# A change to a kernel

A Trainium2 kernel in raw Bass. Each change is traced through the code before it is run; then its result is given, and at the end why.

## The inputs

From the reference program:

~~~python
D_MODEL = 1024
BATCH = 1
SEQ = 256
DEPTH = 1
N_BRANCH = 4
BRANCH_WIDTH = 512
RWKV_HEADS = 8
RWKV_HEAD_DIM = BRANCH_WIDTH // RWKV_HEADS
RWKV_DECAY_RANK = 64
RWKV_ICL_RANK = 64
RWKV_VALUE_RANK = 32
RWKV_GATE_RANK = 128
RWKV_LNX_EPS = 64e-5
HGRN_HEADS = 4
HGRN_HEAD_DIM = BRANCH_WIDTH // HGRN_HEADS
MLSTM_HEADS = 4
MLSTM_HEAD_DIM = BRANCH_WIDTH // MLSTM_HEADS
CHUNK = 64
LRU_BLOCKS = 8
LRU_BLOCK_DIM = BRANCH_WIDTH // LRU_BLOCKS
LRU_C = 8.0
CONV_WIDTH = 4
N_EXPERTS = 32
TOP_K = 4
D_EXPERT = 1024
SWIGLU_LIMIT = 7.0
SWIGLU_ALPHA = 1.702
EXPERT_BLOCK = 128
D_PLE = 256
LN_EPS = 1e-5
NORM_EPS = 1e-6
DEEPNORM_ALPHA = (2 * DEPTH) ** 0.25
DEEPNORM_BETA = (8 * DEPTH) ** -0.25
RWKV_SPLITS = (BRANCH_WIDTH, BRANCH_WIDTH, BRANCH_WIDTH, RWKV_DECAY_RANK, RWKV_ICL_RANK, RWKV_GATE_RANK)
RWKV_COLS = 3 * BRANCH_WIDTH + RWKV_DECAY_RANK + RWKV_ICL_RANK + RWKV_GATE_RANK
HGRN_COLS = 4 * BRANCH_WIDTH
MLSTM_COLS = 4 * BRANCH_WIDTH + 2 * MLSTM_HEADS
def setup_inputs(seed=0):
    out = dict(first_inputs(seed))
    for name, value in second_inputs(seed + 1).items():
        if name != "x":
            out[name + "_2"] = value
    return out
def setup_inputs(seed=0):
    import zlib
    import numpy as np
    out = dict(_drawn_inputs(seed))
    spreads = {}
    factors = {'rwkv_w2': 4.174,
     'rwkv_a0': 3.367,
     'rwkv_k_k': 3.4,
     'rwkv_k_a': 3.491,
     'rwkv_lnx_g': 4.004,
     'rwkv_lnx_b': 6.003,
     'hgrn_norm_w': 3.9,
     'mlstm_conv_b': 5.312,
     'mlstm_i_bias': 200.0,
     'mlstm_norm_w': 3.444,
     'lru_bx': 22.247,
     'lru_ba': 37.956,
     'router_b': 2.779,
     'expert_b_gu': 8.0,
     'expert_b_down': 6.397,
     'ln2_b': 2.947,
     'norm_g_2': 3.534,
     'b_ada_2': 8.0,
     'pool_scale_2': 2.982}
    for name, (base, spread) in spreads.items():
        noise = np.random.default_rng([zlib.crc32(name.encode()), seed]).standard_normal(out[name].shape)
        drawn = base * np.exp(spread * noise) if base else spread * noise
        out[name] = jnp.asarray(drawn.astype(out[name].dtype))
    for name, factor in factors.items():
        out[name] = (out[name] * factor).astype(out[name].dtype)
    return out
~~~

## The kernel

This version passes the check below. Parts that the changes do not touch are left out, as marked.

~~~python
import numpy as np
import concourse.bass as bass
from concourse import mybir
from contextlib import ExitStack
F32 = mybir.dt.float32
I32 = mybir.dt.int32
ALU = mybir.AluOpType
ACT = mybir.ActivationFunctionType
AX = mybir.AxisListType
P = 128
T = 256
TT = T // P
D = 1024
KD = D // P
W = 512
# ... lines 16 to 21 left out
EXPERTS = 32
CAP = 64
GU = 2 * D
# ... lines 25 to 28 left out
def _place():
    at = 0
    for name, n in (("ident", 128), ("headsum", 128), ("level", 7 * 128), ("strict64", 64), ("upper64", 64), ("eye64", 64),
# ... lines 32 to 38 left out
def constants():
# ... lines 40 to 44 left out
    put("ident", s == t)
# ... lines 46 to 55 left out
    put("eye32", s % EXPERTS == np.arange(EXPERTS)[None, :])
# ... lines 57 to 89 left out
UNITS = (["D xr", "D gate", "C q", "ada 0", "C k", "ada 1", "C if", "C v", "ada 2", "C o", "ada 3", "B f", "B q",
          "B i", "B g", "G D 0", "G D 1", "Wb D", "A r", "A k", "A v", "A x", "G C 0", "G C 1", "Wb C", "G B 0", "G B 1", "Wb B",
          "G A 0", "G A 1", "Wb A", "out 0", "out 1", "pp"])
# ... lines 93 to 96 left out
PROJ = (["D xr 0", "D xr 1", "D gate 0", "D gate 1", "C q 0", "C q 1", "ada rows 0", "C k 0", "C k 1", "ada rows 1", "C if",
# ... lines 98 to 103 left out
        + ["pT"] + [f"pp {i}" for i in range(4)]
# ... lines 105 to 135 left out
def unit_no(name):
    return UNITS.index(name)
def unit2_no(name):
    return UNITS2.index(name)
# ... lines 140 to 143 left out
def build(nc, ins, consts, outs):
    stack = ExitStack()
    with stack:
        arena = stack.enter_context(nc.sbuf_tensor("arena", [P, ARENA], F32))
# ... lines 148 to 151 left out
        def sig(name):
            if name not in signals:
                signals[name] = stack.enter_context(nc.semaphore(name.replace(" ", "_")))
            return signals[name]
        def room(at, *shape):
            n = int(np.prod(shape))
            v = arena[:, at:at + n]
            if len(shape) == 2:
                v = v.rearrange("p (a b) -> p a b", b=shape[1])
            if len(shape) == 3:
                v = v.rearrange("p (a b c) -> p a b c", b=shape[1], c=shape[2])
            return v
        def over(v, n):
            return v.unsqueeze(len(v.shape)).to_broadcast(list(v.shape) + [n])
# ... lines 166 to 187 left out
        assert LOW + 11790 <= RING, (LOW, RING)
        def c(name, lo=0, hi=None):
            a, n = CONST[name]
            return CO[:, a + lo:a + (n if hi is None else hi)]
        def pv(name, lo=0, hi=None):
            a, n = VEC[name]
            return PV[:, a + lo:a + (n if hi is None else hi)]
        ident = c("ident")
# ... lines 196 to 206 left out
        assert at <= HIGH + 3 * UNIT
# ... lines 208 to 222 left out
        assert at <= RING
# ... lines 224 to 239 left out
        assert at <= HIGH + 3 * UNIT
# ... lines 241 to 247 left out
        assert sl[7] + 1024 <= RING
# ... lines 249 to 268 left out
        ESEL = room(at, CAP)[0:2 * EXPERTS]; at += CAP
        RW = room(at, KD, EXPERTS); at += KD * EXPERTS
        RB = room(at, EXPERTS); at += EXPERTS
        (lg, above, tie, cum, ex, sel, gates_, rank, tmp_r) = (room(at + 64 * n, TT, EXPERTS) for n in range(9)); at += 9 * 64
        mx8 = room(at, TT, 8); at += 16
        few = room(at, 8, TT); at += 16
        load = room(at, EXPERTS); at += EXPERTS
        top = room(at, 4); at += 4
        total = room(at, 1).bitcast(I32); at += 4
        BD = room(at, D)[0:EXPERTS]; at += D
        GTT = room(at, T)[0:EXPERTS]; at += T
        BGU = room(at, D)[0:2 * EXPERTS]; at += D
# ... lines 281 to 285 left out
        XG = room(at, 4, 2, CAP); at += 512
        XR = room(at, W); at += W
        PICK = room(at, TT, CAP); at += TT * CAP
        PICKW = room(at, TT, P); at += TT * P
        PTW = room(at, T); at += T
        mixv = room(at, TT, D)
        GH = room(at, W); at += W
        UH = room(at, W); at += W
        SGH = room(at, W); at += W
        CB2 = room(at, KD, 32); at += KD * 32
        SEL2 = room(at, 1); at += 1
        ADAROW2 = room(at, 2, W); at += 2 * W
        ADAW2 = [room(HIGH, KD, W), room(HIGH + UNIT, KD, W)]
        assert at <= RING, (at, RING)
# ... lines 300 to 307 stand in the diff
        RELB = room(at, 24)[0:32]; at += 24
        HOT = room(at, BKT)[0:32]; at += BKT
        TAB = room(at, BKT)[0:24]; at += BKT
        assert at <= LOW
        at = SMALLS
        G8 = room(at, P)[0:8]; at += P
        st2 = room(at, 2, 12); mv2 = room(at + 24, 2, 2); rs2 = room(at + 28, 2); ss2 = room(at + 30, 2)
        rs3 = room(at + 32, 2); ss3 = room(at + 60, 2, 3)
        den = room(at + 44, 2, 4); nmax = room(at + 52, 2, 4)
        st1 = room(at + 66, 2, 12); mv1 = room(at + 90, 2, 2); rs1 = room(at + 94, 2)
        assert at + 96 <= RING
# ... lines 319 to 331 left out
        assert at <= SMALLS
# ... lines 333 to 338 left out
        assert at <= HIGH + 3 * UNIT
# ... lines 340 to 353 left out
        def ring(n):
            return RING + (n % 3) * UNIT
        w_in = ins["w_in_first"]
        def unit_source(name):
# ... lines 358 to 369 left out
            if name.startswith("Wb"):
                return ins["w_branch"][0, "ABCD".index(name[-1])].rearrange("(k p) n -> p k n", p=P), (KW, D)
            half = int(name[-1]) if name != "pp" else 0
            if name.startswith("ada"):
                return ins["w_ada_2"][0, :, half * W:half * W + W].rearrange("(k p) n -> p k n", p=P), (KD, W)
            if name == "pp":
                return ins["ple_proj_w"][0].rearrange("(k p) n -> p k n", p=P), (TT, D)
            return ins["w_out"][0, :, half * W:half * W + W].rearrange("(k p) n -> p k n", p=P), (KD, W)
        def weights(name):
            return room(ring(unit_no(name)), *unit_source(name)[1])
        def unit2_source(name):
            if name.startswith("Wb2"):
                src = ins["w_attn_br_2" if name[-1] == "a" else "w_pool_br_2"][0]
                return src.rearrange("(k p) n -> p k n", p=P), (KW, D)
            if name.startswith("out2"):
                half = int(name[-1])
# ... lines 386 to 392 stand in the diff
            if name.startswith("out2"):
                return sig("small_full"), small_no(f"mix2 {2 + 2 * int(name[-1])}") + 1
            if name.startswith("g2"):
# ... lines 396 to 405 stand in the diff
        named = dict(XT=XT, x1=x1, MERGED=MERGED, YA=YT["A"], YB=YT["B"], YC=YT["C"], YD=YT["D"])
        def unit_used(name):
            if name.startswith("Wb"):
                return sig("small_full"), small_no(f"{name} 3") + 1
            if name.startswith("out"):
                return sig("small_full"), small_no(f"mix {2 + int(name[-1])}") + 1
            if name.startswith("ada"):
                return sig("proj_full"), proj_no(f"ada rows {name[-1]}") + 1
            if name == "pp":
                return sig("proj_full"), proj_no("pp 3") + 1
            if name in ("C if", "A x"):
                return sig("proj_full"), proj_no(name) + 1
            if name.startswith("G"):
                return sig("proj_full"), proj_no(f"{name[:-1]}{2 * int(name[-1]) + 1}") + 1
            return sig("proj_full"), proj_no(f"{name} 1") + 1
# ... lines 421 to 428 stand in the diff
                    sp.wait_ge(*unit_used(UNITS[n - 3]))
                src, _ = unit_source(name)
                if n == 0:
                    sp.dma_start(weights(name)[:, :, 0:T], src[:, :, 0:T]).then_inc(sig("first_half"), 16)
                    sp.dma_start(weights(name)[:, :, T:W], src[:, :, T:W]).then_inc(sig("unit_in_0"), 16)
                    continue
                sp.dma_start(weights(name), src).then_inc(sig(f"unit_in_{n % 3}"), 16)
                if n == 2:
# ... lines 437 to 468 stand in the diff
                sp.dma_start(ADAW2[i], half.rearrange("(k p) n -> p k n", p=P)).then_inc(sig(f"ada_in_{i}"), 16)
            for n, name in enumerate(UNITS2):
                if n == 1:
                    sp.wait_ge(sig("down_used"), n_steps)
                if n == 2:
                    sp.wait_ge(sig("y_full"), n_steps)
                if n >= 3:
                    sp.wait_ge(*unit2_used(UNITS2[n - 3]))
                if n == 3:
                    sp.wait_ge(sig("table_stored"), 16)
                    sp.wait_ge(sig("small_full"), small_no("ada rows 5") + 1)
                    tab = bass.AP(tensor=scratch.tensor, offset=P - 1, ap=[[24 * BKT - 1, P], [BKT, 24], [1, T]])
                    sp.dma_start(HK, tab).then_inc(sig("hankel_loaded"), 16)
                sp.dma_start(weights2(name), unit2_source(name)[0]).then_inc(sig(f"unit2_in_{n % 3}"), 16)
            for j in range(TT):
                for half in range(2):
                    cols = slice(half * W, half * W + W)
                    sp.wait_ge(sig("final"), 2 * j + half + 1)
                    sp.dma_start(outs[0][0, j * P:(j + 1) * P, cols], x3[:, j, cols]).then_inc(sig("stored"), 16)
            sp.wait_ge(sig("stored"), 16 * 2 * TT)
        @block.gpsimd
        def _(pool):
            pool.dma_start(ifb[0:4, 0:1], ins["mlstm_i_bias"].rearrange("a b -> b a")).then_inc(sig("ifb_loaded"), 16)
            pool.dma_start(ifb[0:4, 1:2], ins["mlstm_f_bias"].rearrange("a b -> b a")).then_inc(sig("ifb_loaded"), 16)
            for n, (lo, src) in enumerate(((0, ins["c_2"][0]), (8, ins["norm_g_2"][0]), (16, ins["b_ada_2"][0]))):
                cnt = 24 if n == 2 else 8
                pool.dma_start(PROW2[lo:lo + cnt, :], src.rearrange("(a b) -> a b", b=P)).then_inc(sig("prow2_loaded"), 16)
# ... lines 496 to 498 left out
            for t_, name in ((WX, "lru_wx"), (WAD, "lru_wa")):
                for odd in range(2):
                    pool.dma_start(t_[64 * odd:64 * odd + 64, :, 64 * odd:64 * odd + 64],
                                   ins[name][0, odd::2].rearrange("g i j -> i g j")).then_inc(sig("wx_loaded"), 16)
            pool.dma_start(WA2[0:64, :], ins["rwkv_w2"][0]).then_inc(sig("w2_loaded"), 16)
            pool.dma_start(WA2[64:128, :], ins["rwkv_a2"][0]).then_inc(sig("w2_loaded"), 16)
            pool.dma_start(G2, ins["rwkv_g2"][0]).then_inc(sig("w2_loaded"), 16)
            pool.wait_ge(sig("proj_full"), proj_no("A g 1") + 1)
            for dst, src in ((RELB, ins["rel_bias_2"]), (HOT, consts["hot"]), (TAB, consts["mask"])):
                pool.dma_start(dst, src).then_inc(sig("table_loaded"), 16)
# ... lines 509 to 513 left out
            pool.dma_start(bcg, ins["ln1_g"][0].partition_broadcast(P)).then_inc(sig("ln1_loaded"), 16)
            pool.dma_start(bcb, ins["ln1_b"][0].partition_broadcast(P)).then_inc(sig("ln1_loaded"), 16)
            pool.wait_ge(sig("merged"), 4)
            for dst, src in ((RW, ins["router_w"][0].rearrange("(k p) e -> p k e", p=P)),
                             (RB, ins["router_b"][0].partition_broadcast(P)),
                             (BD, ins["expert_b_down"][0]), (BGU[0:EXPERTS], ins["expert_b_gu"][0, :, 0:D]),
                             (BGU[EXPERTS:2 * EXPERTS], ins["expert_b_gu"][0, :, D:GU]),
                             (PTOK, ins["p"][0, 0].rearrange("(j p) d -> p j d", p=P))):
                pool.dma_start(dst, src).then_inc(sig("router_loaded"), 16)
            pool.wait_ge(sig("ple_full"), 16)
            pool.dma_start(ln2g, ins["ln2_g"][0].partition_broadcast(P)).then_inc(sig("ln2_loaded"), 16)
            pool.dma_start(ln2b, ins["ln2_b"][0].partition_broadcast(P)).then_inc(sig("ln2_loaded"), 16)
# ... lines 526 to 529 left out
            pool.dma_start(POOLW, ins["pool_w_2"][0].rearrange("g c e -> c g e")).then_inc(sig("poolw_loaded"), 16)
            pool.dma_start(fing, ins["final_g_2"].partition_broadcast(P)).then_inc(sig("fing_loaded"), 16)
        @block.tensor
        def _(pe):
            def unit(name):
                n = unit_no(name)
# ... lines 536 to 591 left out
            for g in range(4):
                ps = small(f"x {g}")
                for k in range(2):
                    for j in range(TT):
                        mm = pe.transpose(ps[:, k * T + j * P:k * T + j * P + P], XTOK[:, j, (2 * g + k) * P:(2 * g + k + 1) * P], ident)
# ... lines 597 to 606 left out
            pe.transpose(small("vectors")[:, 0:NVEC], PROW[0:NVEC, :], ident[0:NVEC, 0:NVEC]).then_inc(sig("small_full"), 1)
            pe.wait_ge(sig("prow2_loaded"), 48)
            pe.transpose(small("vectors2")[:, 0:40], PROW2[0:40, :], ident[0:40, 0:40]).then_inc(sig("small_full"), 1)
# ... lines 610 to 647 left out
            for n, r in enumerate((uC, mC)):
                for j in range(TT):
                    mm = pe.transpose(ps[:, 8 * n + 4 * j:8 * n + 4 * j + 4], r[:, j * P:j * P + P], ident[0:4, 0:4])
# ... lines 651 to 678 left out
            def turned(b, src, done):
                pe.wait_ge(sig(done), 1)
                for i in range(2):
                    ps = small(f"{b} {i}")
                    for m in range(2):
                        for j in range(TT):
                            mm = pe.transpose(ps[:, m * T + j * P:m * T + j * P + P], src[:, j, (2 * i + m) * P:(2 * i + m + 1) * P], ident)
# ... lines 686 to 737 left out
            def to_tokens(name, src):
                for i in range(2):
                    ps = proj(f"A {name} {i}")
                    for m in range(4):
                        mm = pe.transpose(ps[:, m * P:m * P + P], src[:, m, i * P:i * P + P], ident)
# ... lines 743 to 785 left out
            def turned_bank(name, v, i):
                ps = small(f"A {name} {i}")
                for n in range(8):
                    for ch in range(2):
                        lo = CH * ch
                        mm = pe.matmul(ps[lo:lo + CH, n * CH:n * CH + CH], chunk(v, 8 * i + n, ch), ident[lo:lo + CH, lo:lo + CH], start=True, stop=True)
# ... lines 792 to 803 left out
            for name, src in (("At", kkA), ("Bt", bA)):
                to_tokens(name, src)
# ... lines 806 to 810 left out
            for l in range(1, 5):
# ... lines 812 to 820 left out
                elif l == 2:
                    merge_quarter("C", 3)
                elif l == 3:
# ... lines 824 to 833 left out
                elif l == 2:
                    gate_quarter("G B 0", 0)
                elif l == 3:
# ... lines 837 to 846 left out
                elif l == 2:
                    gate_quarter("G B 0", 1)
                elif l == 3:
# ... lines 850 to 865 left out
            for j in range(TT):
                copied("AkT", 1)
                ps = small(f"A W {j}")
                for h in range(8):
                    for ch in range(2):
                        rows_ = slice(CH * ch, CH * ch + CH)
                        mm = pe.matmul(ps[rows_, h * CH:h * CH + CH], chunk(AkT, mat(j, h), ch), Vt[rows_, j, h * CH:h * CH + CH], start=True, stop=True)
# ... lines 873 to 884 left out
            for j in range(TT):
                copied("W", j)
                ps = small(f"A U0 {j}")
                for h in range(8):
                    for ch in range(2):
                        rows_ = slice(CH * ch, CH * ch + CH)
                        mm = pe.matmul(ps[rows_, h * CH:h * CH + CH], chunk(DTa, mat(j, h), ch), WU[rows_, j, h * CH:h * CH + CH], start=True, stop=True)
# ... lines 892 to 913 left out
            def y_of_states(j):
                pe.wait_ge(sig("A_state"), 2 * j + 1)
                banks = [small(f"A Z {j} {odd}") for odd in range(2)]
                for pair_ in range(4):
                    cols = slice(pair_ * CH, pair_ * CH + CH)
# ... lines 919 to 926 left out
            def rows_of_y(j):
# ... lines 928 to 931 left out
                for h in range(8):
                    cols = slice(h * CH, h * CH + CH)
                    for step, (lhs, rhs) in enumerate(((RbT, Ut), (RkT, Vt))):
                        for cp in range(2):
                            rows_ = slice(CH * cp, CH * cp + CH)
                            mm = pe.matmul(ps[rows_, cols], chunk(lhs, mat(j, h), cp), rhs[rows_, j, cols],
                                           start=step == 0, stop=step == 1, skip_group_check=True)
                mm.then_inc(sig("small_full"), 1)
            def y_turned(j):
                pe.wait_ge(sig("A_normed"), j + 1)
                ps = small(f"A yT {j}")
                for m in range(4):
                    mm = pe.transpose(ps[:, m * P:m * P + P], Ysum.rearrange("p (j h) e -> p j (h e)", j=TT)[:, j, m * P:m * P + P], ident)
# ... lines 945 to 966 left out
            def mixed(j, half):
                w = unit(f"out {half}")
                ps = small(f"mix {2 * j + half}")
# ... lines 970 to 974 left out
            def x1_turned(j):
                pe.wait_ge(sig("x1_done"), j + 1)
                for g in range(2):
                    ps = small(f"x1 {j} {g}")
                    for m in range(4):
                        k = 4 * g + m
                        mm = pe.transpose(ps[:, m * P:m * P + P], x1[:, j, k * P:k * P + P], ident)
                    mm.then_inc(sig("small_full"), 1)
            def logits(j):
# ... lines 984 to 986 left out
                for k in range(KD):
                    mm = pe.matmul(ps[:, 0:EXPERTS], XT[:, k, j * P:j * P + P], RW[:, k, :], start=k == 0, stop=k == KD - 1)
# ... lines 989 to 1002 left out
            def embedding(i):
                n, quarter = divmod(i, 2)
                half, j = divmod(n, 2)
                w = unit("pp")
                if quarter == 0:
                    pe.wait_ge(sig("proj_out"), proj_no("pT") + 1)
                    ps = proj(f"pp {n}")
                ps, lo = proj_bank[proj_no(f"pp {n}") % 4], quarter * T
                for k in range(2):
                    mm = pe.matmul(ps[:, lo:lo + T], PTT[:, k, j * P:j * P + P], w[:, k, half * W + lo:half * W + lo + T], start=k == 0, stop=k == 1)
# ... lines 1013 to 1016 left out
            for k in range(2):
                for j in range(TT):
                    mm = pe.transpose(ps[:, k * T + j * P:k * T + j * P + P], PTOK[:, j, k * P:k * P + P], ident)
# ... lines 1020 to 1038 left out
            pe.wait_ge(sig("gates_ready"), 1)
            ps = small("gateT")
            for j in range(TT):
                mm = pe.transpose(ps[0:EXPERTS, j * P:j * P + P], gates_[:, j, :], ident)
            mm.then_inc(sig("small_full"), 1)
            def gather(bank):
                for j in range(TT):
                    for half in range(2):
                        mm = pe.matmul(bank[CAP * half:CAP * half + CAP, :], PICK[:, j, :], x1[:, j, half * W:half * W + W],
                                       start=j == 0, stop=j == 1, skip_group_check=True)
# ... lines 1049 to 1055 stand in the diff
                    pe.matmul(acc_bank[2 * j + half][:, :], GTT[:, j * P:j * P + P], BD[:, half * W:half * W + W], start=False, stop=False, skip_group_check=True)
            pe.wait_ge(sig("pick_ready"), 1)
            gather(small("picked")).then_inc(sig("small_full"), 1)
            pe.wait_ge(sig("small_out"), small_no("picked") + 1)
            turn_rows(small("xg")).then_inc(sig("small_full"), 1)
            def scatter(tiles_=range(TT), first=False):
                for j in tiles_:
                    for half in range(2):
                        lo = CAP * half
                        mm = pe.matmul(acc_bank[2 * j + half][:, :], PTW[lo:lo + CAP, j * P:j * P + P], YSB[lo:lo + CAP, :],
                                       start=first, stop=False, skip_group_check=True)
                return mm
            pe.nop().then_inc(sig("ptw_full"), 1)
            pe.wait_ge(sig("small_out"), small_no("xg") + 1)
            def embed(i, j):
                for k in range(KD):
                    mm = pe.matmul(x_bank[:, 0:P], XT[:, k, j * P:j * P + P], PLEW[:, k, bass.ds((i % 8) * P, P)], start=k == 0, stop=k == KD - 1)
                mm.then_inc(sig("ple_full"), 1)
# ... lines 1074 to 1085 stand in the diff
                pe.wait_ge(sig("esel_ready"), i + 1)
                for n, bank in enumerate((gate_bank, up_bank)):
                    for half in range(2):
                        mm = pe.matmul(bank[CAP * half:CAP * half + CAP, :], ESEL[EXPERTS * n:EXPERTS * n + EXPERTS],
                                       BGU[EXPERTS * n:EXPERTS * n + EXPERTS, half * W:half * W + W], start=False, stop=True, skip_group_check=True)
                mm.then_inc(sig("gu_full"), 1)
                if before != 0:
                    if before == 1:
                        pe.wait_ge(sig("proj_out"), proj_no("pp 3") + 1)
                    pe.wait_ge(sig("y_ready"), i)
                    pe.wait_ge(sig("ptw_ready"), i + 1)
# ... lines 1097 to 1103 stand in the diff
                    mm = pe.transpose(y_bank[:, j * P:j * P + P], PICKW[:, j, :], ident)
                mm.then_inc(sig("ptw_full"), 1)
                pe.wait_ge(sig("h_ready"), i + 1)
                for m in range(4):
                    mm = pe.transpose(gate_bank[:, m * P:m * P + P], GH.rearrange("s (p k) -> s p k", k=4)[:, :, m], ident)
                mm.then_inc(sig("ht_full"), 1)
                pe.wait_ge(sig("rows_ready"), i + 1)
                turn_rows(up_bank).then_inc(sig("rows_turned"), 1)
# ... lines 1112 to 1119 stand in the diff
                                           start=u == 0 and m == 0, stop=u == 1 and m == 3, skip_group_check=True)
                    if u == 0:
                        mm.then_inc(sig("down_used"), 1)
                mm.then_inc(sig("y_full"), 1)
# ... lines 1124 to 1142 stand in the diff
                scatter((j,)).then_inc(sig("experts_done"), 1)
            def unit2(name):
                n = unit2_no(name)
                pe.wait_ge(sig(f"unit2_in_{n % 3}"), 16 * (n // 3 + 1))
                return weights2(name)
            def channels2(what, banks=(0, 1)):
                w = unit2(what)
                for b in banks:
                    name = f"{what} {b}" if what[:2] != "g2" else f"{what[:-1]}{int(what[-1]) * 2 + b}"
# ... lines 1152 to 1188 left out
            for j in range(TT):
                pe.wait_ge(sig("x2n_done"), j + 1)
                for ps, lo, full_ in ((small(f"h {j}"), 0, "small_full"), (proj(f"H {j}"), 4, "proj_full")):
                    for m in range(4):
                        mm = pe.transpose(ps[:, m * P:m * P + P], base[:, j, (lo + m) * P:(lo + m + 1) * P], ident)
                    mm.then_inc(sig(full_), 1)
                if j == 1:
                    pe.wait_ge(sig("small_out"), small_no("ada 5") + 1)
                    pe.transpose(small("gate8")[0:8, 0:P], MODT[:, 16:24], ident).then_inc(sig("small_full"), 1)
# ... lines 1198 to 1218 left out
            for h in range(HEADS):
# ... lines 1220 to 1222 left out
                for b in range(3):
                    ps = small(f"T {h} {b}")
                    for m in range(4 if b < 2 else 1):
                        mm = pe.transpose(ps[:, m * P:m * P + P], PB[h % 2][:, (4 * b + m) * P:(4 * b + m + 1) * P], ident)
# ... lines 1227 to 1240 left out
            for i in range(2):
                ps = small(f"aT {i}")
                for m in range(2):
                    for j in range(TT):
                        mm = pe.transpose(ps[:, m * T + j * P:m * T + j * P + P], attn[:, j, (2 * i + m) * P:(2 * i + m + 1) * P], ident)
# ... lines 1246 to 1268 left out
        def _(act):
# ... lines 1270 to 1274 left out
            def out(name, dst, func=ACT.Copy, src=None):
# ... lines 1276 to 1278 left out
                v = ps[:, :] if src is None else src(ps)
                if len(dst.shape) == 3 and src is None:
# ... lines 1281 to 1285 left out
            def gates(b, before, banks=range(4)):
                if before:
                    act.wait_ge(sig("merged"), before)
# ... lines 1289 to 1291 left out
            for name, (row, cnt) in VEC.items():
                act.dma_start(PROW[row:row + cnt, :], ins[name].flatten().rearrange("(a b) -> a b", b=P)).then_inc(sig("prow_loaded"), 16)
# ... lines 1294 to 1318 left out
            out("C if", rows[0:4, 0:2, :], src=lambda ps: ps[0:4, :].rearrange("p (a b) -> p a b", b=T))
# ... lines 1320 to 1423 left out
            def embedding(i):
                half, j = divmod(i, 2)
                out(f"pp {i}", base[:, j, half * W:half * W + W])
# ... lines 1427 to 1432 left out
            act.nop().then_inc(sig("ple_sig"), 1)
            def expert_step(i, embed):
                act.wait_ge(sig("g_ready"), i + 1)
                act.activation(SGH, GH, ACT.Sigmoid, scale=1.702).then_inc(sig("sig_ready"), 1)
                act.wait_ge(sig("gathered"), i + 2)
                act.activation(XR, x_bank[:, :], ACT.Copy).then_inc(sig("rows_ready"), 1)
                act.wait_ge(sig("ht_full"), i + 1)
                act.activation(HM.rearrange("p m s c -> p (m s c)"), gate_bank[:, :], ACT.Copy).then_inc(sig("hm_ready"), 1)
                act.wait_ge(sig("rows_turned"), i + 1)
                act.activation(XG.rearrange("p m s c -> p (m s c)"), up_bank[:, :], ACT.Copy).then_inc(sig("xg_ready"), 1)
# ... lines 1443 to 1456 stand in the diff
            def squares_of_x2(j):
                act.wait_ge(sig("x2_done"), j + 1)
                do(act.activation(base[:, j, :], x2[:, j, :], ACT.Square, accum_out=ss2[:, j:j + 1]), "squared")
                rsqrt(ss2[:, j:j + 1], "rms_var", "rms_rstd", j + 1)
            def modulated(j):
                n = proj_no(f"H {j}")
                act.wait_ge(sig("proj_full"), n + 1)
                for m in range(4):
                    k = 4 + m
# ... lines 1466 to 1497 left out
            for h in range(HEADS):
# ... lines 1499 to 1506 left out
                elif h < 4:
                    out(f"U {b}", u0[:, 2 * b:2 * b + 2, 16:])
                elif h < 6:
# ... lines 1510 to 1516 left out
            for n, before in (("g2a", 0), ("g2p", 1)):
                if before:
                    act.wait_ge(sig("merged2"), before)
# ... lines 1520 to 1528 left out
        def _(dve):
# ... lines 1530 to 1534 left out
            def full(name):
                n = small_no(name)
                dve.wait_ge(sig("small_full"), n + 1)
                assert count.get("small_out", 0) == n, (name, n, count.get("small_out", 0))
# ... lines 1539 to 1559 left out
            do(dve.tensor_reduce(SEL, ident.rearrange("p (a b) -> p a b", b=32)[:, :, 0], AX.X, ALU.add), "cond_ready")
# ... lines 1561 to 1576 left out
            def conv(dst, src, w, b, tiles_):
                for m in range(tiles_):
                    do(TS(dst[:, m, :], src[:, m, 0:T], w(0, m), b(m), ALU.mult, ALU.add))
                    for tap in range(1, 4):
                        do(STT(dst[:, m, :], src[:, m, tap:tap + T], w(tap, m), dst[:, m, :], ALU.mult, ALU.add))
# ... lines 1582 to 1715 left out
            def shifted(n):
                dve.wait_ge(sig("proj_out"), proj_no("A r 0") + n + 1)
                ms = slice(2 * n, 2 * n + 2)
# ... lines 1719 to 1721 left out
            for j in range(TT):
                do(TTn(aB[:, 4 * j:4 * j + 4, :], tiles(full(f"B diag {j}"), P), along(ident, 4), ALU.mult), "small_out")
# ... lines 1724 to 1772 left out
            for i in range(TT):
                ms = slice(8 * i, 8 * i + 8)
# ... lines 1775 to 1783 left out
            for i in range(TT):
                ms = slice(8 * i, 8 * i + 8)
# ... lines 1786 to 1797 left out
            for l in range(1, 5):
# ... lines 1799 to 1801 left out
                elif l == 2:
# ... lines 1803 to 1854 left out
            def y_of_states(j):
                rows_ = slice(0 if j else CH, P)
                for odd in range(2):
                    ps = full(f"A Z {j} {odd}")[rows_, 0:256].rearrange("p (a v) -> p a v", v=CH)
                    do(dve.tensor_copy(Ysum[rows_, 8 * j + odd:8 * j + 8:2, :], ps), "small_out")
# ... lines 1860 to 1867 left out
            def y_centred(j):
                hs = slice(8 * j, 8 * j + 8)
                centre(Ysum[:, hs, :], Ysq[:, hs, :], stA[:, 0, hs], stA[:, 1, hs], CH, 64e-5)
                do(TS(stA[:, 1, hs], stA[:, 1, hs], 1.0 / CH, 64e-5, ALU.mult, ALU.add), "A_var")
            def y_normed(j):
                hs = slice(8 * j, 8 * j + 8)
                dve.wait_ge(sig("A_rstd"), j + 1)
                do(TTn(Ysum[:, hs, :], Ysum[:, hs, :], over(stA[:, 1, hs], CH), ALU.mult), "A_normed")
            def y_gated(j):
                ps = full(f"A yT {j}")
                dve.wait_ge(sig("table_stored"), 16)
                cols = slice(j * P, j * P + P)
# ... lines 1880 to 1908 left out
            def residual(j, half_):
                cols = slice(half_ * W, half_ * W + W)
# ... lines 1911 to 1915 left out
            def logits(j):
                dve.wait_ge(sig("router_loaded"), 96)
                do(TTn(lg[:, j, :], full(f"logits {j}")[:, 0:EXPERTS], RB, ALU.add), "small_out")
            do(dve.tensor_copy(ESEL, c("eye32", 0, 1)[0:2 * EXPERTS].to_broadcast([2 * EXPERTS, CAP])), "esel_ready")
            dve.nop().then_inc(sig("ptw_ready"), 1)
            dve.nop().then_inc(sig("ple_mul"), 1)
# ... lines 1922 to 1932 left out
            def largest(j):
# ... lines 1934 to 1937 left out
                do(dve.tensor_tensor_scan(cum[:, j, :], c("ones", 0, EXPERTS), tie[:, j, :], 0.0, ALU.mult, ALU.add))
# ... lines 1939 to 1943 left out
            do(TTn(cum, cum, over(few[:, 1, :], EXPERTS), ALU.is_le))
# ... lines 1945 to 1950 left out
            do(TTn(gates_, gates_, over(few[:, 3, :], EXPERTS), ALU.mult), "gates_ready")
            ps = full("rank")
            do(dve.tensor_reduce(top[:, 0:1], ps[:, 64:96], AX.X, ALU.max))
            do(STT(rank, ps[:, 0:64].rearrange("p (a b) -> p a b", b=EXPERTS), 4096.0, sel, ALU.add, ALU.mult), "small_out")
            do(TS(rank, rank, -4096.0, None, ALU.add))
            def pick(dst, e, ready, weight):
                for j in range(TT):
                    if weight:
                        op = TS(dst[:, j, :].rearrange("p (s c) -> p s c", s=2), along(c("slot"), 2), rank[:, j, bass.ds(e, 1)], gates_[:, j, bass.ds(e, 1)], ALU.is_equal, ALU.mult)
                    else:
                        op = TS(dst[:, j, :], c("slot"), rank[:, j, bass.ds(e, 1)], None, ALU.is_equal)
                op.then_inc(sig(ready), 1)
            pick(PICK, 0, "pick_ready", False)
            do(dve.tensor_copy(GTT, full("gateT")[0:EXPERTS, 0:T]), "small_out")
            do(TS(top[:, 1:2], top[:, 0:1], float(CAP), 1.0, ALU.is_gt, ALU.add))
            for n in (2, 3):
                do(STT(top[:, 1:2], top[:, 0:1], float(n * CAP), top[:, 1:2], ALU.is_gt, ALU.add))
            do(TS(total, top[:, 1:2], float(EXPERTS), None, ALU.mult), "total_ready")
            do(dve.tensor_copy(XR, full("picked")[:, :]), "small_out")
            dve.nop().then_inc(sig("gathered"), 1)
            do(dve.tensor_copy(XG.rearrange("p m s c -> p (m s c)"), full("xg")[:, :]), "small_out")
            dve.nop().then_inc(sig("xg_ready"), 1)
            LINKS = 3
            def expert_step(i, tile):
                link = [0]
                def then(ins_):
                    link[0] += 1
                    ins_.then_inc(sig("expert_chain"), 1)
                    dve.wait_ge(sig("expert_chain"), LINKS * i + link[0])
                e, nxt = i % EXPERTS, (i + 1) % EXPERTS
                dve.wait_ge(sig("ptw_full"), i + 1)
                pick(PICKW, e, "pickw_ready", True)
                dve.wait_ge(sig("pickw_ready"), i + 1)
                then(TS(rank[:, :, bass.ds(e, 1)], rank[:, :, bass.ds(e, 1)], -float(CAP), None, ALU.add))
                dve.wait_ge(sig("gathered"), i + 1)
                pick(PICK, nxt, "pick_ready", False)
                dve.wait_ge(sig("gu_full"), i + 1)
                TS(GH, gate_bank[:, :], 7.0, None, ALU.min).then_inc(sig("g_ready"), 1)
                then(TS(UH, up_bank[:, :], 7.0, -7.0, ALU.min, ALU.max))
                dve.tensor_copy(ESEL, c("eye32")[0:2 * EXPERTS, bass.ds(nxt, 1)].to_broadcast([2 * EXPERTS, CAP])).then_inc(sig("esel_ready"), 1)
                dve.wait_ge(sig("sig_ready"), i + 1)
                then(TTn(GH, GH, SGH, ALU.mult))
                STT(GH, UH, 1.0, GH, ALU.add, ALU.mult).then_inc(sig("h_ready"), 1)
                dve.wait_ge(sig("ptw_full"), i + 2)
# ... lines 1995 to 2012 stand in the diff
            def summed(j, half_):
                v = base[:, j, half_ * W:half_ * W + W]
                do(TTn(v, acc_bank[2 * j + half_][:, :], v, ALU.add))
            def rms(j):
                dve.wait_ge(sig("squared"), j + 1)
                do(TS(ss2[:, j:j + 1], ss2[:, j:j + 1], 1.0 / D, 1e-6, ALU.mult, ALU.add), "rms_var")
            def x2_scaled(j):
                dve.wait_ge(sig("rms_rstd"), j + 1)
                do(TS(base[:, j, :], x2[:, j, :], ss2[:, j:j + 1], None, ALU.mult), "x2n_done")
# ... lines 2022 to 2053 left out
            def maxima(h):
                for b, (gs, lo, n) in enumerate(((slice(0, 2), 0, T), (slice(2, 3), 2 * T, T), (slice(0, 3), 3 * T, P))):
# ... lines 2056 to 2080 left out
            src = u0
            dve.wait_ge(sig("counts_loaded"), 16)
            for n in range(4):
                w_, dst = 1 << n, (uA, uB)[n % 2]
                do(TTn(dst[:, n:, w_:], src[:, n:, w_:], src[:, n:, 0:T + 16 - w_], ALU.add))
                if n < 3:
                    do(dve.tensor_copy(dst[:, n:, 0:w_], src[:, n:, 0:w_]))
                do(TTn(pooled[:, n, :], dst[:, n, 16:], c("level64", n * T, n * T + T), ALU.mult))
                do(TTn(pooled[:, n, :], pooled[:, n, :], u0[:, n, 16:], ALU.subtract))
                src = dst
# ... lines 2091 to 2112 left out
            def last(j):
# ... lines 2114 to 2120 left out
                for half in range(2):
                    cols = slice(half * W, half * W + W)
# ... lines 2123 to 2125 left out
def kernel(**inputs):
# ... lines 2127 to 2131 left out
    arrays, ins, consts = {}, {}, {}
    for name, a in inputs.items():
# ... lines 2134 to 2137 left out
        ins[name] = nc.dram_tensor(f"in_{name}", a.shape, _mybir.dt.from_np(a.dtype), kind="ExternalInput").ap()
    hot, mask = bias_tables()
    for name, a in (("consts", constants()), ("hot", hot), ("mask", mask), ("poolcnt", pool_counts())):
        arrays[f"shape_{name}"] = a
        consts[name] = nc.dram_tensor(f"shape_{name}", a.shape, F32, kind="ExternalInput").ap()
    out = nc.dram_tensor("out", (1, T, D), F32, kind="ExternalOutput").ap()
    build(nc, ins, consts, [out])
    r = _run(nc, [arrays], core_ids=[0])
    return r.results[0]["out"]
~~~

## The check

Each version is built for the chip and then run in the instruction-level simulator with its race detector on. The run must end, and the outputs must be finite and agree with the reference within bounds. A version can fail by a data race, a semaphore race, a deadlock, NaN or inf, wrong values, a read of memory that it has not written, or a refusal by the build. The simulator fills memory that was never written with NaN and refuses most reads of bytes that still belong to an earlier tile. The race detector takes semaphore waits and drains, with what follows from them, as order. Queue order serves between TensorE's matmuls and transposes, except in the row-tile case below; on another engine it does not order a compute instruction's write after an earlier compute instruction's read, whatever the distance. It also counts as data races, when nothing orders them, two engines on one PSUM bank and 32-partition quadrant, reads included; two matmuls from different row tiles of one tiling mode into one bank and quadrant; and two Pool instructions in which different Q7 cores both read or both write the same 16 partitions, the cores being counted from each operand's start partition. A wait on an engine's compute instruction covers its earlier compute instructions. Most reads of SBUF or PSUM bytes last written under another tensor's name are refused, padding included.

## Change 1, to the kernel above

~~~diff
--- before.py
+++ after.py
@@ -300,8 +300,8 @@
         HM = PTOK.rearrange("p j d -> p (j d)").rearrange("p (m s c) -> p m s c", m=4, s=2)
         gate_bank, up_bank, y_bank, x_bank = small_bank
         acc_bank = proj_bank
-        slots = [4, 3, 5, unit_no("out 0") % 3, unit_no("out 1") % 3, unit_no("pp") % 3]
-        assert sorted(slots) == list(range(6))
+        slots = [4, 2, unit_no("out 0") % 3, unit_no("pp") % 3]
+        assert slots[1:] == [unit_no("out 1") % 3, 1, 0]
         SMALLS = RING - 256
         assert at <= SMALLS
         at = LOW - 1024
@@ -386,7 +386,7 @@
                 return ins["w_out_2"][0, :, half * W:half * W + W].rearrange("(k p) n -> p k n", p=P), (KD, W)
             return ins["w_in_2"][0, :, COL2[name]:COL2[name] + W].rearrange("(k p) n -> p k n", p=P), (KD, W)
         def weights2(name):
-            return room(ring(unit2_no(name) + slots[3]), *unit2_source(name)[1])
+            return room(ring(unit2_no(name) + slots[2]), *unit2_source(name)[1])
         def unit2_used(name):
             if name.startswith("Wb2"):
                 return sig("small_full"), small_no(f"{name} 3") + 1
@@ -396,10 +396,10 @@
                 return sig("proj_full"), proj_no(f"{name[:-1]}{2 * int(name[-1]) + 1}") + 1
             return sig("proj_full"), proj_no(f"{name} 1") + 1
         def expert_unit(e, u):
-            if u < 4:
-                src = ins["expert_w_gu"][0, bass.ds(e, 1), u * 2 * P:(u + 1) * 2 * P, :]
-                return src.rearrange("e (p k) n -> p (e k) n", p=P), (2, GU)
-            src = ins["expert_w_down"][0, bass.ds(e, 1), (u - 4) * 4 * P:(u - 3) * 4 * P, :]
+            if u < 2:
+                src = ins["expert_w_gu"][0, bass.ds(e, 1), u * 4 * P:(u + 1) * 4 * P, :]
+                return src.rearrange("e (p k) n -> p (e k) n", p=P), (4, GU)
+            src = ins["expert_w_down"][0, bass.ds(e, 1), (u - 2) * 4 * P:(u - 1) * 4 * P, :]
             return src.rearrange("e (p k) n -> p (e k) n", p=P), (4, D)
         def expert_room(u):
             return room(RING + slots[u] * UNIT, *expert_unit(0, u)[1])
@@ -421,8 +421,11 @@
         block = stack.enter_context(nc.Block())
         @block.sync
         def _(sp):
-            def first_expert(u):
-                sp.dma_start(expert_room(u), expert_unit(0, u)[0]).then_inc(sig(f"expert_in_{u}"), 16)
+            def expert_rows(e, u, half):
+                rows_ = slice(2 * half, 2 * half + 2)
+                sp.dma_start(expert_room(u)[:, rows_, :], expert_unit(e, u)[0][:, rows_, :]).then_inc(sig(f"expert_in_{u}"), 16)
+            def expert(e, u):
+                sp.dma_start(expert_room(u), expert_unit(e, u)[0]).then_inc(sig(f"expert_in_{u}"), 16)
             sp.dma_start(XTOK, ins["x"][0].rearrange("(j p) d -> p j d", p=P)).then_inc(sig("x_loaded"), 16)
             for n, name in enumerate(UNITS):
                 if n >= 3:
@@ -437,32 +440,40 @@
                     sp.dma_start(CO[:, P:], consts["consts"][:, P:]).then_inc(sig("const_loaded"), 16)
                 if name == "Wb A":
                     sp.wait_ge(sig("small_full"), small_no("A U0 1") + 1)
-                    first_expert(0)
+                    expert_rows(0, 0, 0)
                 if name == "out 1":
                     sp.wait_ge(sig("small_full"), small_no("A Y 1") + 1)
-                    first_expert(1)
-                    first_expert(2)
+                    expert_rows(0, 0, 1)
+                    expert_rows(0, 1, 1)
             ple_rows = ins["ple_gate_w"][0].rearrange("(k p) n -> p k n", p=P)
             sp.wait_ge(*unit_used("out 0"))
-            first_expert(3)
+            expert(0, 2)
             sp.wait_ge(*unit_used("out 1"))
-            first_expert(4)
+            expert_rows(0, 1, 0)
             sp.dma_start(PLEW[:, 0:4, :], ple_rows[:, 0:4, :]).then_inc(sig("ple_in"), 16)
             sp.wait_ge(sig("x1_done"), 2)
             sp.dma_start(PLEW[:, 4:8, :], ple_rows[:, 4:8, :]).then_inc(sig("ple_in"), 16)
             sp.wait_ge(*unit_used("pp"))
-            first_expert(5)
+            expert(0, 3)
             sp.wait_ge(sig("total_ready"), 1)
             n_steps = sp.value_load(total[0:1, 0:1], min_val=EXPERTS, max_val=EXPERTS * T // CAP)
-            with sp.Fori(1, n_steps) as i:
-                for u in range(6):
-                    if u < 4:
-                        sp.wait_ge(sig("gu_used"), 4 * i + (u - 3))
-                    elif u == 4:
+            for u in range(2):
+                for half in range(2):
+                    sp.wait_ge(sig("gu_used"), 2 * u + half + 1)
+                    expert_rows(1, u, half)
+            sp.wait_ge(sig("down_used"), 1)
+            expert(1, 2)
+            sp.wait_ge(sig("y_full"), 1)
+            expert(1, 3)
+            with sp.Fori(2, n_steps) as i:
+                for u in range(4):
+                    if u < 2:
+                        sp.wait_ge(sig("gu_used"), 4 * i + (2 * u - 2))
+                    elif u == 2:
                         sp.wait_ge(sig("down_used"), i)
                     else:
                         sp.wait_ge(sig("y_full"), i)
-                    sp.dma_start(expert_room(u), expert_unit(i % EXPERTS, u)[0]).then_inc(sig(f"expert_in_{u}"), 16)
+                    expert(i % EXPERTS, u)
             for i in range(2):
                 sp.wait_ge(sig("gu_used"), 4 * n_steps)
                 half = ins["w_ada_2"][0, :, (4 + i) * W:(5 + i) * W]
@@ -1049,7 +1060,7 @@
                 return mm
             def turn_rows(bank):
                 for m in range(4):
-                    mm = pe.transpose(bank[:, m * P:m * P + P], XR.rearrange("s (u p k) -> s u p k", u=2, k=2)[:, m // 2, :, m % 2], ident)
+                    mm = pe.transpose(bank[:, m * P:m * P + P], XR.rearrange("s (p k) -> s p k", k=4)[:, :, m], ident)
                 return mm
             def expert_bias(j):
                 for half in range(2):
@@ -1074,12 +1085,12 @@
             def expert_step(i, tile, before=None):
                 pe.wait_ge(sig("xg_ready"), i + 1)
                 for k in range(KD):
-                    if k % 2 == 0:
-                        pe.wait_ge(sig(f"expert_in_{k // 2}"), 16 * i + 16)
-                        w = expert_room(k // 2)
+                    if k % 4 == 0:
+                        pe.wait_ge(sig(f"expert_in_{k // 4}"), 16 * i + 48 if before is None else 32 * i + 32)
+                        w = expert_room(k // 4)
                     for n, bank in enumerate((gate_bank, up_bank)):
                         for half in range(2):
-                            mm = pe.matmul(bank[CAP * half:CAP * half + CAP, :], XG[:, k % 4, k // 4, :], w[:, k % 2, n * D + half * W:n * D + half * W + W],
+                            mm = pe.matmul(bank[CAP * half:CAP * half + CAP, :], XG[:, k % 4, k // 4, :], w[:, k % 4, n * D + half * W:n * D + half * W + W],
                                            start=k == 0, stop=False, skip_group_check=True)
                     if k % 2:
                         mm.then_inc(sig("gu_used"), 1)
@@ -1097,7 +1108,7 @@
                     scatter(first=before == 1)
                 pe.wait_ge(sig("pick_ready"), i + 2)
                 if tile is not None:
-                    pe.wait_ge(sig("ple_sig"), i + 1)
+                    pe.wait_ge(sig("ple_sig"), i - 7)
                 gather(x_bank).then_inc(sig("gathered"), 1)
                 pe.wait_ge(sig("pickw_ready"), i + 1)
                 for j in range(TT):
@@ -1112,8 +1123,8 @@
                 pe.wait_ge(sig("ptw_ready"), i + 2)
                 pe.wait_ge(sig("hm_ready"), i + 1)
                 for u in range(2):
-                    pe.wait_ge(sig(f"expert_in_{4 + u}"), 16 * i + 16)
-                    w = expert_room(4 + u)
+                    pe.wait_ge(sig(f"expert_in_{2 + u}"), 16 * i + 16)
+                    w = expert_room(2 + u)
                     for m in range(4):
                         for half in range(2):
                             mm = pe.matmul(y_bank[CAP * half:CAP * half + CAP, :], HM[:, m, u, :], w[:, m, half * W:half * W + W],
@@ -1124,19 +1135,21 @@
                 if tile is not None:
                     pe.wait_ge(sig("ple_in"), 32)
                     embed(i, tile)
-            expert_step(0, 0, 0)
-            expert_step(1, 0, 1)
+            expert_step(0, None, 0)
+            expert_step(1, None, 1)
+            with pe.Fori(2, 8) as i:
+                expert_step(i, None)
             for j in range(TT):
-                with pe.Fori(max(2, 8 * j), 8 * j + 8) as i:
+                with pe.Fori(8 * j + 8, 8 * j + 16) as i:
                     expert_step(i, j)
             pe.wait_ge(sig("ple_sig"), 17)
             pe.wait_ge(sig("total_ready"), 1)
             n_steps = pe.value_load(total[0:1, 0:1], min_val=EXPERTS, max_val=EXPERTS * T // CAP)
-            with pe.Fori(16, 18) as i:
+            with pe.Fori(24, 26) as i:
                 expert_step(i, None)
             for j in range(TT):
                 expert_bias(j)
-            with pe.Fori(18, n_steps) as i:
+            with pe.Fori(26, n_steps) as i:
                 expert_step(i, None)
             pe.wait_ge(sig("last_y_ready"), 1)
             for j in range(TT):
@@ -1443,14 +1456,16 @@
                 act.wait_ge(sig("y_full"), i + 1)
                 act.activation(YSB, y_bank[:, :], ACT.Copy).then_inc(sig("y_ready"), 1)
                 if embed:
-                    act.wait_ge(sig("ple_full"), i + 1)
-                    act.wait_ge(sig("ple_mul"), i + 1)
+                    act.wait_ge(sig("ple_full"), i - 7)
+                    act.wait_ge(sig("ple_mul"), i - 7)
                     act.activation(SGP, x_bank[:, 0:P], ACT.Sigmoid).then_inc(sig("ple_sig"), 1)
-            with act.Fori(0, 16) as i:
+            with act.Fori(0, 8) as i:
+                expert_step(i, False)
+            with act.Fori(8, 24) as i:
                 expert_step(i, True)
             act.wait_ge(sig("total_ready"), 1)
             n_steps = act.value_load(total[0:1, 0:1], min_val=EXPERTS, max_val=EXPERTS * T // CAP)
-            with act.Fori(16, n_steps) as i:
+            with act.Fori(24, n_steps) as i:
                 expert_step(i, False)
             act.wait_ge(sig("y_ready"), n_steps)
             act.nop().then_inc(sig("last_y_ready"), 1)
@@ -1995,18 +2010,20 @@
                 dve.tensor_copy(PTW, y_bank[:, 0:T]).then_inc(sig("ptw_ready"), 1)
                 assert link[0] == LINKS
                 if tile is not None:
-                    dve.wait_ge(sig("ple_sig"), i + 2)
+                    dve.wait_ge(sig("ple_sig"), i - 6)
                     v = base[:, tile, bass.ds((i % 8) * P, P)]
                     TTn(v, v, SGP, ALU.mult).then_inc(sig("ple_mul"), 1)
+            with dve.Fori(0, 8) as i:
+                expert_step(i, None)
             for j in range(TT):
-                with dve.Fori(8 * j, 8 * j + 8) as i:
+                with dve.Fori(8 * j + 8, 8 * j + 16) as i:
                     expert_step(i, j)
             dve.wait_ge(sig("ple_mul"), 17)
             do(STT(base, x1, ALPHA, base, ALU.mult, ALU.add))
             do(dve.tensor_copy(CB2, over(PV2[:, 0:8], 32)))
             do(dve.tensor_reduce(SEL2, ident.rearrange("p (a b) -> p a b", b=32)[:, :, 0], AX.X, ALU.add), "cond_ready")
             n_steps = dve.value_load(total[0:1, 0:1], min_val=EXPERTS, max_val=EXPERTS * T // CAP)
-            with dve.Fori(16, n_steps) as i:
+            with dve.Fori(24, n_steps) as i:
                 expert_step(i, None)
             dve.wait_ge(sig("experts_done"), 1)
             dve.wait_ge(sig("ln2_loaded"), 32)
~~~

### Trace

1. The hunks in order.
   - `slots` becomes four entries; the assert names ring places 2, 1 and 0.
   - `weights2` offsets by `slots[2]` instead of `slots[3]`.
   - `expert_unit` makes two gate/up units of (4, GU) and two down units of (4, D).
   - SP: `expert_rows` and `expert` replace `first_expert`. The first expert's loads are split, expert 1 is loaded by hand, and the loop starts at 2. Semaphores: `expert_in_0..3`, `gu_used`, `down_used`, `y_full`.
   - `turn_rows` uses a k=4 interleave of `XR`.
   - PE: `expert_in` counts and the indices `w[:, k % 4]`; `ple_sig` counts; `expert_room(2 + u)`; tiles move from steps 0..15 to 8..23.
   - ACT and DVE: the same shift by 8 for `ple_full`, `ple_mul`, `ple_sig`.

2. Places. Counting `UNITS` from 0: "out 0" is 31, "out 1" is 32, "pp" is 33, so the remainders are 1, 2, 0. `slots` is [4, 2, 1, 0] and the assert holds. One (4, D) unit is 4096 floats and one (4, GU) unit is 8192, two ring-sized places. Unit 0 covers places 4 and 5, unit 1 places 2 and 3, unit 2 place 1, unit 3 place 0. These tile 0..5 with no overlap, the same total as the old six.

3. Do the first loads hit live data? `expert_rows(0, 0, 0)` writes place 4 after "A U0 1", as the old unit 0 did. `expert_rows(0, 0, 1)` writes place 5 and `expert_rows(0, 1, 1)` place 3, both after "A Y 1", the same places and gate as the old units 2 and 1. `expert_rows(0, 1, 0)` writes place 2 after `unit_used("out 1")`, which is "mix 3", its last reader. `expert(0, 2)` writes place 1 after "out 0" is used, and `expert(0, 3)` place 0 after "pp". All closed.

4. Do the `expert_in` counts fit? For units 0 and 1, expert 0 brings 32, expert 1 another 32, each later one 16. Step 0 waits for 32·0+32 = 32, step 1 for 64, step 2 for 16·2+48 = 80 = 64+16, and step 31 for 544 = 64+16·30. For units 2 and 3, step i waits for 16i+16, one load per step. Correct.

5. Two DMAs in flight now share a semaphore; the Trainium skill's DMA page warns that completions from a later DMA can fill an earlier count. Can that happen here? The PE waits only for the sum of both halves. The next load of unit 0 needs `gu_used` ≥ 1, raised after the PE passed 32; the next of unit 1 needs 3, raised after it passed `expert_in_1` at 32. Expert 2's unit 0 waits for `gu_used` 6, after the PE passed 64. No partial count can satisfy a wait.

6. Reuse of gate/up places. `gu_used` rises at k = 1, 3, 5, 7, so by 4 per step. Expert 1's rows wait for 1, 2, 3, 4, matching the row pairs just read. In the loop, unit u must await k = 4u+3 of step i-1, count 4(i-1)+2u+2 = 4i+2u-2. The code has that: i=2 gives 6 and 8, i=31 gives 122 and 124. The down units wait for `down_used` i and `y_full` i, meaning that step i-1 has finished with them. Closed inside the expert loops.

7. Layout. The weight row on partition p, index k of unit u is u·512+4p+k. `turn_rows` puts feature 4p+m of each half in column block m, and `XG[:, k % 4, k // 4, :]` selects half k//4, element k%4. They pair with `w[:, k % 4, ...]`. The rows match.

8. The shift by 8. At step 8 the gather waits for `ple_sig` 1 (the ACT nop). `embed` then raises `ple_full` to 1, ACT waits for `ple_full` 1 and `ple_mul` 1 and raises `ple_sig` to 2, and DVE waits for 2. At step 15 the DVE wait is 9, at step 23 it is 17, and the later waits for 17 agree. Column blocks i%8 run 0..7 for each tile. Steps 0..7 omit the embedding on all three engines. ACT trips 0..7, 8..23, 24.. and PE trips 0, 1, 2..7, 8..15, 16..23, 24, 25, 26.. each cover every step. `n_steps` is at least 32. In steps 0..7 `x_bank` is read by ACT into `XR`, and `rows_ready` orders that before the next gather. Closed.

9. What follows the expert loops on SP? The next writes are `ADAW2[i]` at `HIGH` and `HIGH + UNIT`, in the high area that gate/up units use, after `gu_used` ≥ 4·n_steps. Every gate/up matmul of the last step is then done. Closed.

10. Next is `for n, name in enumerate(UNITS2)`. For n = 0 no condition applies, so SP issues `sp.dma_start(weights2(name), ...)` with nothing beyond `gu_used` 4·n_steps and earlier waits. Its place is `ring(0 + slots[2])` = RING + (1 % 3)·UNIT, place 1. Who last used place 1? Previously it held gate/up unit 3, so the `gu_used` wait sufficed. Now `expert_room(2)` = RING + `slots[2]`·UNIT is place 1 as well: the first down unit.

11. Does any other wait cover the last step's reads of it? The last trip of the SP loop, i = n_steps-1, waits for `down_used` n_steps-1, which covers step n_steps-2 only, and then loads the last expert's down unit into place 1. The last step reads it in `pe.matmul(y_bank..., HM[:, m, u, :], w[:, m, ...])` with u = 0, and only afterwards raises `down_used` to n_steps. The wait for that value stands at `if n == 1`, after the n = 0 DMA has been issued. The PE raises `gu_used` to 4·n_steps at k = 7; bias matmuls, transposes, the wait for `h_ready` and the wait for `hm_ready` lie between that and the down matmuls. The DMA write is therefore unordered with those reads.

12. Is it also unordered with the load of the last expert's unit 2? The PE's wait for `expert_in_2` comes after its `gu_used` increment, so `gu_used` does not imply that this load landed. The SKILL's DMA page orders two DMAs only by a completion semaphore, so the two writes of place 1 are unordered too. At n = 1, place 2 is gate/up unit 1, and at n = 2, place 0 is down unit 3 behind `y_full` n_steps; both are covered.

13. Weighing. Counts, layout and the embedding shift hold; `UNITS2[0]` alone overwrites the first down unit at the end of the expert phase without a wait on `down_used`. The lack of order is fixed in the program and holds for any `n_steps`. Wrong values might follow from the same overwrite, but the race detector should meet the conflicting accesses first. The forecast is a data race in SBUF.

Verdict before the run: it fails with a data race (chance of passing: 4 in 100).

### Result

The version failed with a data race.

~~~text
RaceCondition: Single-core race (core 0)
WRITE(arena) without proper synchronization with prior op WRITE(arena) that updates expert_in_2 to 512, but this WRITE only waited on expert_in_2 >= 496. Both are SDMA packets (numbered per (queue, engine) ring, over the whole run, in the order their producers registered them): prior is packets on HWDGE queue of SP (qSPDynamicHW) engines 0,1,2,3,4,5,6,7,8,9,10,11,12,13,14,15 (#169 on engine 0); current is packets on HWDGE queue of SP (qSPDynamicHW) engines 0,1,2,3,4,5,6,7,8,9,10,11,12,13,14,15 (#173 on engine 0): same ring (engine 0), but no packet from #169 up to (not including) #173 carries  [cut]
Prior Instruction I-184 :  SP DMACopy out=[dt.float32@arena_set+32720:[[53200, 128], [1, 4096]], R64[SP_bcreg0_lo:SP_bcreg0_hi]] in=[dt.float32@in_expert_w_down_set:R[SP_tmp_182][[4096, 128], [1, 4096]], R64[SP_bcreg0_lo:SP_bcreg0_hi]] queue=qSPDynamicHW mode=Copy oob_is_err=True cce_op=AluOpType.bypass single_packet=False ant_dge_precooked=True  update:S[expert_in_2]+=16
Current Instruction I-199 :  SP DMACopy out=[dt.float32@arena_set+32720:[[53200, 128], [512, 8], [1, 512]]] in=[dt.float32@in_w_in_2_set+1024:[[8192, 128], [1048576, 8], [1, 512]]] queue=qSPDynamicHW mode=Copy oob_is_err=True cce_op=AluOpType.bypass single_packet=False ant_dge_precooked=True  update:S[unit2_in_0]+=16
~~~

## Trying a fix

Steps 10 to 12 found it: I-184 is the last `expert(i % EXPERTS, u)` with u = 2, taking `expert_in_2` to 512; I-199 is the `UNITS2[0]` load, ordered only after 496. Place 1 needs `down_used` at `n_steps` before n = 0.

~~~diff
--- before.py
+++ after.py
@@ -480,5 +480,5 @@
                 sp.dma_start(ADAW2[i], half.rearrange("(k p) n -> p k n", p=P)).then_inc(sig(f"ada_in_{i}"), 16)
             for n, name in enumerate(UNITS2):
-                if n == 1:
+                if n == 0:
                     sp.wait_ge(sig("down_used"), n_steps)
                 if n == 2:
~~~

PE raises `down_used` to `n_steps` only after waiting for `expert_in_2` at 16·`n_steps` and reading place 1, so the wait orders both the earlier write and the reads. It also stands for n = 1. No deadlock arises: the last expert's loads are issued before it. What remains is a fault in left-out code that this race hid, such as a later reader of a shifted place; the printed counts and places show none. Chance of passing: 91 in 100.

The patched version passed the check.

The run confirms that with `down_used` at `n_steps` awaited at n = 0 the check passes; the patched version was not run on a chip. The patch cures the fault: the wait now precedes the DMA that needs it, and n = 1 keeps it by program order. It gives up starting the `UNITS2[0]` load before the last step's first down matmuls finish, but no part of the change. The same wait just before the `UNITS2` loop would serve equally.

## Why change 1 failed

The deciding rule comes from the Trainium skill's DMA page: even on one ring a later DMA's write is not ordered after an earlier DMA's write, and the order that a kernel author has is a wait for the earlier one's full completion count, made directly or through another engine that waited for it. Before the change, place 1 held a gate/up unit, so the `gu_used` wait protected the first `UNITS2` load. A chip could be harmed as well, since `w_in_2` data may replace expert weights before PE reads them (not run).

The trace in hindsight. The forecast was right. Steps 10 to 12 decided it and hold. Step 11's overlap with the PE reads is also real by the code, though the message stops at the write pair. Step 9's placing of `ADAW2` rests on the value of `HIGH`, which is left out, and step 3 takes the arena layout as given. The patched version keeps the split loads, the `expert_in` counts, the `XR` layout and the shift by 8, so the simulator raises nothing against steps 3 to 8.

To carry over. When a change reassigns the ring places of looped loads, recheck for each load after the loop which unit last held its place. Then check that the wait issued before that DMA covers the final trip's load and reads of that unit.
